# A change to a kernel

A Trainium2 kernel in Tile for eight cores. Each change is traced through the code before it is run; then its result is given, and at the end why.

## The inputs

From the reference program:

~~~python
D_MODEL = 2048
BATCH = 1
SEQ = 512
DEPTH = 1
PLE_DIM = 256
HEAD_DIM = 128
ATTN_HEADS = 8
RET_HEADS = 8
ATTN_WIDTH = ATTN_HEADS * HEAD_DIM
RET_WIDTH = RET_HEADS * HEAD_DIM
MIX_WIDTH = ATTN_WIDTH + RET_WIDTH
IN_COLS = 3 * ATTN_WIDTH + 4 * RET_WIDTH
D_FF = -(-(8 * D_MODEL) // (3 * 256)) * 256
MOBA_BLOCK = 256
MOBA_TOPK = 3
MOBA_Q_CHUNK = 32
RET_CHUNK = 128
ROPE_THETA = 10000.0
RMS_EPS = 1e-6
NEG_INF = -1e30
kernel_name = "hymba_moba_retnet_hybrid_layer"
_drawn_inputs = setup_float32
def setup_float32(seed: int = 0) -> dict:
    key = jax.random.key(0)
    ks = jax.random.split(key, 20)
    f32 = jnp.float32
    nrm = lambda k, shape, fan: jax.random.normal(k, shape, f32) * (fan ** -0.5)
    gain = lambda k, shape: 1.0 + 0.05 * jax.random.normal(k, shape, f32)
    return {
        "x": jax.random.normal(ks[0], (BATCH, SEQ, D_MODEL), f32),
        "p": jax.random.normal(ks[1], (DEPTH, BATCH, SEQ, PLE_DIM), f32),
        "g_mix": gain(ks[2], (DEPTH, D_MODEL)),
        "w_in": nrm(ks[3], (DEPTH, D_MODEL, IN_COLS), D_MODEL),
        "q_norm": gain(ks[4], (DEPTH, HEAD_DIM)),
        "k_norm": gain(ks[5], (DEPTH, HEAD_DIM)),
        "g_ret": gain(ks[6], (DEPTH, RET_WIDTH)),
        "w_o": nrm(ks[7], (DEPTH, MIX_WIDTH, D_MODEL), MIX_WIDTH),
        "g_ffn": gain(ks[8], (DEPTH, D_MODEL)),
        "w_gate": nrm(ks[9], (DEPTH, D_MODEL, D_FF), D_MODEL),
        "w_up": nrm(ks[10], (DEPTH, D_MODEL, D_FF), D_MODEL),
        "w_down": nrm(ks[11], (DEPTH, D_FF, D_MODEL), D_FF),
        "g_ple": gain(ks[12], (DEPTH, D_MODEL)),
        "w_ple_gate": nrm(ks[13], (DEPTH, D_MODEL, D_MODEL), D_MODEL),
        "b_ple_gate": 0.01 * jax.random.normal(ks[14], (DEPTH, D_MODEL), f32),
        "w_ple_proj": nrm(ks[15], (DEPTH, PLE_DIM, D_MODEL), PLE_DIM),
    }
def setup_float32(seed=0):
    import zlib
    import numpy as np
    out = dict(_drawn_inputs(seed))
    spreads = {}
    factors = {'q_norm': 8.0, 'k_norm': 8.0, 'g_ret': 2.746, 'g_ple': 23.881, 'b_ple_gate': 200.0}
    for name, (base, spread) in spreads.items():
        noise = np.random.default_rng([zlib.crc32(name.encode()), seed]).standard_normal(out[name].shape)
        drawn = base * np.exp(spread * noise) if base else spread * noise
        out[name] = __import__('jax').numpy.asarray(drawn.astype(out[name].dtype))
    for name, factor in factors.items():
        out[name] = (out[name] * factor).astype(out[name].dtype)
    return out
def setup_inputs():
    return {k: jnp.asarray(v).astype(jnp.bfloat16) for k, v in setup_float32(0).items()}
~~~

## The kernel

This version passes the check below.

~~~python
import numpy as np
from concourse import bass, mybir
GROUPS = [list(range(8))]
ALL = ("core_a", "core_b", "hbm")
BF = mybir.dt.bfloat16
F32 = mybir.dt.float32
ACT = mybir.ActivationFunctionType
ALU = mybir.AluOpType
AXX = mybir.AxisListType.X
P = 128
NT = 4
EPS = 1e-6
NEG = -1e30
def input_shard_spec():
    return {
        "x": (None, None, ALL),
        "w_in": (None, None, ALL),
        "g_mix": (None, ALL),
        "w_o": (None, None, ALL),
        "w_gate": (None, None, ALL),
        "w_up": (None, None, ALL),
        "w_down": (None, ALL, None),
        "w_ple_gate": (None, None, ALL),
        "w_ple_proj": (None, None, ALL),
        "g_ffn": (None, ALL),
        "g_ple": (None, ALL),
        "b_ple_gate": (None, ALL),
        "g_ret": (None, ALL),
    }
def _rope_tables():
    pos = np.arange(512, dtype=np.float32)
    fa = np.power(np.float32(10000.0), -np.arange(0, 128, 2, dtype=np.float32) / np.float32(128))
    fr = np.power(np.float32(10000.0), -np.linspace(0.0, 1.0, 64, dtype=np.float32))
    out = []
    for f in (fa, fr):
        ang = (pos[:, None] * f[None, :].astype(np.float32)).astype(np.float32)
        out += [np.cos(ang), np.sin(ang)]
    tab = np.stack(out, axis=1).astype(np.float32)
    return np.ascontiguousarray(tab.reshape(NT, P, 4 * 64).transpose(1, 0, 2).reshape(P, -1))
def _consts():
    q = np.arange(P)
    mask = np.where(q[None, :] > q[:, None], np.float32(NEG), np.float32(0.0))
    h = np.arange(8, dtype=np.float32)
    lg = np.log(1.0 - np.power(2.0, -5.0 - h)).astype(np.float32)
    lg = np.broadcast_to(lg, (P, 8)).copy().view(np.uint16).view(mybir.dt.np(BF))
    return np.concatenate([np.concatenate([np.eye(P, dtype=np.float32), mask], axis=1).astype(mybir.dt.np(BF)), lg], axis=1)
def kernel(tc, ins, outs):
    nc = tc.nc
    v, s, pe, sp = nc.vector, nc.scalar, nc.tensor, nc.sync
    out = outs[0][0]
    x = ins["x"][0]
    rope_d = nc.inline_tensor(_rope_tables(), name="rope_tab")
    const_d = nc.inline_tensor(_consts(), name="const_tab")
    from contextlib import ExitStack
    with ExitStack() as es:
        wp = es.enter_context(tc.sbuf_pool(name="weights", bufs=1))
        wsh = es.enter_context(tc.sbuf_pool(name="wshared", bufs=16))
        cp = es.enter_context(tc.sbuf_pool(name="consts", bufs=1))
        w1 = es.enter_context(tc.sbuf_pool(name="work1", bufs=1))
        wk = es.enter_context(tc.sbuf_pool(name="work", bufs=2))
        bg = es.enter_context(tc.sbuf_pool(name="big", bufs=10))
        ps = es.enter_context(tc.psum_pool(name="psum", bufs=8))
        def big(shape, dt=BF):
            return bg.tile(shape, dt, name="big", tag="big")
        def bank(dt=F32):
            return ps.tile([P, 512 if dt == F32 else 1024], dt, name="bank", tag="bank")
        order = [[("x", 0), ("x", 1), ("z", 0), ("z", 1), ("x", 2), ("mix", 0)], [("z", 2), ("x1", 0), ("mix", 1)], [("x1", 1), ("z", 3), ("mix", 2)],
                 [("rs", 0)], [("x1", 2), ("x2", 0), ("mix", 3)], [("rs", 1)], [("x1", 3), ("o", 0), ("x2", 1)], [("rs", 2)],
                 [("o", 1), ("x2", 2)], [("aa", 0), ("aa", 1), ("xh", 0), ("xh", 1), ("o", 2), ("o", 3)]]
        opened = {}
        def open_next():
            if not order or order[0][0][0] == "rs":
                return
            dsts = [[big([P, 8, {"o": 256, "mix": 256, "aa": 128, "z": 128, "xh": 128 + 2 * t}.get(kind, 258)], F32 if kind == "z" else BF)
                     for _ in range(2 if (kind, t) == ("x", 2) else 1)] for kind, t in order[0]]
            cm = tc.collective(replica_groups=GROUPS, shared_outs=[d_[:] for dst in dsts for d_ in dst], sems=len(dsts))
            cc = cm.__enter__()
            for key, dst, sem in zip(order[0], dsts, cc.sems):
                opened[key] = [cm, cc, dst, sem, 0]
        def send(kind, t, *srcs):
            e = opened[kind, t]
            how = {"rearrange": "R p S f -> S p R f"} if kind in ("aa", "z") else {"repeat": "R p f -> S p R f"}
            e[4] = sum(e[1].remote_dma_broadcast_einops(d_[:], src, remote_sem=e[3], **how) for d_, src in zip(e[2], srcs))
        def recv(kind, t):
            cm, cc, dst, sem, inc = opened.pop((kind, t))
            cc.wait_inc(sem, inc, acquire=[d_[:] for d_ in dst])
            if not opened:
                cm.__exit__(None, None, None)
                order.pop(0)
                open_next()
            return dst if len(dst) > 1 else dst[0]
        def gather(kind, t, src):
            send(kind, t, src)
            return recv(kind, t)
        def reduce_scatter(t, dst, src):
            assert order.pop(0) == [("rs", t)]
            with tc.collective(replica_groups=GROUPS, shared_outs=[dst], shared_ins=[src], sems=1) as cc:
                (recv,) = cc.sems
                inc = cc.remote_dma_broadcast_einops(dst, src, remote_sem=recv, reduce="R p S n -> S p n", op=ALU.add)
                cc.wait_inc(recv, inc, acquire=[dst], acquire_for_writing=[src])
            open_next()
        xown = cp.tile([P, NT, 256], BF, name="xown")
        sp.dma_start(out=xown[:], in_=x.rearrange("(t p) c -> p t c", p=P))
        cst = cp.tile([P, 272], BF, name="cst")
        s.dma_start(out=cst[:], in_=const_d[:, :])
        gv = cp.tile([8, P], BF, name="gv")
        gvm = cp.tile([2, P], BF, name="gvm")
        sp.dma_start(out=gvm[:], in_=ins["g_mix"][0].rearrange("(k p) -> k p", p=P))
        warm_in = cp.tile([P, 1], F32, name="warm_in")
        v.memset(warm_in[:], 0.0)
        s.activation(warm_in[:], warm_in[:], ACT.Square)
        qkg = cp.tile([P, 2, P], BF, name="qkg")
        bple = cp.tile([P, 256], BF, name="bple")
        win = [wsh.tile([P, 7, P], BF, name="wsh", tag="wsh") for k in range(16)]
        wv = ins["w_in"][0].rearrange("(k p) (s c) -> k p s c", p=P, s=7)
        paced, win_dma = [], []
        SYNC = mybir.DependencyInfo(mybir.DependencyClass.Sync, mybir.DependencyReason.DATA)
        def load(dst, src, depth=5):
            i = sp.dma_start(out=dst, in_=src)
            i = getattr(i, "ins", i)
            if len(paced) >= depth:
                tc.add_manual_dep(i, paced[-depth].name, SYNC, reason="pace the bulk loads")
            paced.append(i)
            return i
        for k in range(16):
            win_dma.append(load(win[k][:], wv[k], 3 if k < 6 else 4))
            if k == 10:
                for r, n in enumerate(("g_ffn", "g_ple")):
                    sp.dma_start(out=gv[2 * r : 2 * r + 2, :], in_=ins[n][0].rearrange("(k p) -> k p", p=P))
                sp.dma_start(out=gv[4:5, :], in_=ins["g_ret"][:, :])
        rope = cp.tile([P, NT, 2, 2, 64], F32, name="rope")
        rope2 = rope[:].rearrange("p t a b f -> p (t a b f)")
        apid, vpid = s.partition_id(), v.partition_id()
        asend = {j: ((apid * 7 + j) & 7) * P for j in range(7)}
        vsend = {j: ((vpid * 7 + j) & 7) * P for j in (3, 4, 5, 6, 7)}
        arecv = {i: ((((apid + (i + 1)) >> 3) + i) & 7) * P for i in range(7)}
        vrecv = {i: ((((vpid + (i + 1)) >> 3) + i) & 7) * P for i in range(2)}
        wo = [wp.tile([P, 4, 256], BF, name=f"wo{i}") for i in range(4)]
        wgu = [wp.tile([P, 2, 704], BF, name=f"wgu{k}") for k in range(16)]
        decay = cp.tile([P, NT, P], F32, name="decay")
        def load_mid():
            i = load(rope2[:, 0:256], rope_d[:, 0:256], 4)
            tc.add_manual_dep(i, last_copy[0].name, SYNC, reason="these loads behind the first exchange of heads")
            sp.dma_start(out=qkg[:, 0, :], in_=ins["q_norm"][0].partition_broadcast(P))
            sp.dma_start(out=qkg[:, 1, :], in_=ins["k_norm"][0].partition_broadcast(P))
            wov = ins["w_o"][0].rearrange("(k p) c -> p k c", p=P)
            for i in range(4):
                load(wo[i][:], wov[:, 4 * i : 4 * i + 4, :], 4)
                if i == 1:
                    load(rope2[:, 256:512], rope_d[:, 256:512], 4)
            for a, n in enumerate(("w_gate", "w_up")):
                for k in range(16):
                    load(wgu[k][:, a, :], ins[n][0][k * P : (k + 1) * P, :], 4 + a)
            load(rope2[:, 512:1024], rope_d[:, 512:1024])
        wtl = [wp.tile([P, P], BF, name=f"wtl{k}") for k in range(16)]
        def build_tail(a):
            for k in range(16):
                nc.gpsimd.tensor_copy(wtl[k][:, 64 * a : 64 * a + 64], wgu[k][:, a, 640:704])
        rel = decay
        def build_rel():
            nc.gpsimd.iota(rel[:], [[-P, NT], [1, P]], base=P * (NT - 1), channel_multiplier=-1, allow_small_or_imprecise_dtypes=True)
            nc.gpsimd.affine_select(rel[:, NT - 1, :], rel[:, NT - 1, :], [[1, P]], ALU.is_ge, 1e6, base=0, channel_multiplier=-1)
        def build_decay():
            lg = cp.tile([P, 2], F32, name="lg")
            v.memset(lg[:, 1:2], -0.5 * float(np.log(128.0)))
            s.copy(lg[:, 0:1], cst[:, 256:272].bitcast(F32)[:, bass.ds(apid, 1)])
            s.activation(decay[:].rearrange("p a c -> p (a c)"), rel[:].rearrange("p a c -> p (a c)"), ACT.Exp, bias=lg[:, 1:2], scale=lg[:, 0:1])
        wd = {}
        wd5 = [wp.tile([P, 1024], BF, name=f"wd5_{g}") for g in range(2)]
        for g in range(2):
            nc.gpsimd.memset(wd5[g][64:128, :], 0.0)
        def load_late():
            for g in range(2):
                for k in range(6):
                    n = P if k < 5 else 64
                    w = wd5[g] if k == 5 else wsh.tile([P, 1024], BF, name="wsh", tag="wsh")
                    wd[k, g] = w
                    load(w[0:n, :], ins["w_down"][0][k * P : k * P + n, g * 1024 : (g + 1) * 1024])
            for i in range(4):
                w = wsh.tile([P, 4, 256], BF, name="wsh", tag="wsh")
                wpg.append(w)
                load(w[:], wpv[:, 4 * i : 4 * i + 4, :])
            load(bple[:], ins["b_ple_gate"][0].partition_broadcast(P))
            load(pin[:], ins["p"][0, 0].rearrange("(t p) c -> p t c", p=P))
            load(wpj[:], ins["w_ple_proj"][0].rearrange("(k p) c -> p k c", p=P))
        pin = cp.tile([P, NT, 256], BF, name="pin")
        wpj = wp.tile([P, 2, 256], BF, name="wpj")
        wpg = []
        wpv = ins["w_ple_gate"][0].rearrange("(k p) c -> p k c", p=P)
        idb = cst[:, 0:P]
        msk = cst[:, P : 2 * P]
        mcol = cp.tile([P, 1], BF, name="mcol")
        v.memset(mcol[:], 1.0 / 2048.0)
        onb = cp.tile([P, P], BF, name="onb")
        v.memset(onb[:], 1.0)
        gT = cp.tile([P, 7], F32, name="gT")
        gmix, gffn, gple, gret = gT[:, 0:2], gT[:, 2:4], gT[:, 4:6], gT[:, 6:7]
        def gains(lo, n, src):
            gp = bank(BF)
            pe.transpose(gp[:, 0:n], src[0:n, :], idb[0:n, 0:n])
            v.tensor_copy(gT[:, lo : lo + n], gp[:, 0:n])
        idf = cp.tile([P, P], F32, name="idf")
        ms = cp.tile([P, NT], F32, name="ms")
        rxs = cp.tile([P, NT], F32, name="rxs")
        rx = [rxs[:, i : i + 1] for i in range(NT)]
        hT = {}
        I32 = mybir.dt.int32
        def rsqrt(o, i, between=()):
            other = list(between)
            def gap():
                if other:
                    other.pop(0)()
            n = i.shape[1]
            h = wk.tile([P, 4], F32, name="nwh")
            y = wk.tile([P, 4], F32, name="nwy")
            y2 = wk.tile([P, 4], F32, name="nwz")
            hh, yy, zz = h[:, 0:n], y[:, 0:n], y2[:, 0:n]
            v.tensor_scalar(hh, i, EPS, -0.5, ALU.add, ALU.mult)
            gap()
            v.tensor_scalar(yy.bitcast(I32), hh.bitcast(I32), 1, -1, ALU.logical_shift_right, ALU.bitwise_xor)
            gap()
            v.tensor_scalar(yy.bitcast(I32), yy.bitcast(I32), float(0x9EF759E0), None, ALU.add)
            gap()
            for it in range(2):
                for c in range(n):
                    cc = slice(c, c + 1)
                    v.scalar_tensor_tensor(y2[:, cc], y[:, cc], h[:, cc], y[:, cc], ALU.mult, ALU.mult)
                gap()
                v.scalar_tensor_tensor(o if it == 1 else yy, zz, 1.5, yy, ALU.add, ALU.mult)
                if it == 0:
                    gap()
            while other:
                gap()
        def stage_x(t, after=None):
            pay = w1.tile([P, 258], BF, name=f"pay0_{t}")
            jk = wk.tile([P, 256], BF, name="jk0")
            tp = bank(BF)
            for b in range(2):
                pe.transpose(tp[:, b * P : (b + 1) * P], xown[:, t, b * P : (b + 1) * P], idb)
            if t == 0:
                gains(0, 2, gvm)
            s.activation(jk[:], xown[:, t, :], ACT.Square, scale=2048.0**-0.5, accum_out=ms[:, t : t + 1])
            for b in range(2):
                v.tensor_scalar(pay[:, b * P : (b + 1) * P], tp[:, b * P : (b + 1) * P], gmix[:, b : b + 1], None, ALU.mult)
            e = nc.gpsimd if after is not None else v
            i = e.tensor_copy(pay[:, 256:257], ms[:, t : t + 1])
            if after is not None:
                tc.add_manual_dep(getattr(i, "ins", i), after.name, SYNC, reason="this exchange behind the loads that come first")
            e.tensor_tensor(pay[:, 257:258], ms[:, t : t + 1], pay[:, 256:257], ALU.subtract)
            return pay
        def stat_x(m, t):
            for i in range(2):
                v.tensor_reduce(m[:, i : i + 1], hT[t + i][:, :, 256:258], mybir.AxisListType.XY, ALU.add)
        zall, zpay, last_copy = {}, {}, {}
        def own_slot(pf, start, j):
            at = pf[:, bass.ds(start, P)]
            return bass.AP(tensor=at.tensor, offset=at.offset, ap=[list(d) for d in at.ap], runtime_checks=at.runtime_checks,
                           dep_tracking_offset=pf[:, j * P : (j + 1) * P].offset)
        def stage_a(t):
            za, zb = bank(), bank()
            pay = big([P, 8, P], F32)
            zpay[t] = pay
            pf = pay[:].rearrange("p a b -> p (a b)")
            v.memset(own_slot(pf, vsend[7], 7), 0.0)
            for k in range(16):
                st, sp_ = k == 0, k == 15
                hk = hT[t][:, k // 2, (k % 2) * P : (k % 2 + 1) * P]
                pe.matmul(za[:, 0:512], hk, win[k][:, 0:4, :], start=st, stop=sp_)
                pe.matmul(zb[:, 0:384], hk, win[k][:, 4:7, :], start=st, stop=sp_)
                yield
            for j in (4, 0, 5, 1, 6, 2, 3):
                src = za[:, j * P : (j + 1) * P] if j < 4 else zb[:, (j - 4) * P : (j - 3) * P]
                if t == 0 and j > 2:
                    i = v.tensor_scalar(own_slot(pf, vsend[j], j), src, rx[t], None, ALU.mult)
                    last_copy[0] = getattr(i, "ins", i)
                else:
                    s.activation(own_slot(pf, asend[j], j), src, ACT.Copy, scale=rx[t])
            yield
            if t:
                send("z", t, pay[:])
            zall[t] = recv("z", t)
        qkT = [cp.tile([P, 4, P], BF, name=f"qkT{t}") for t in range(NT)]
        vv = [cp.tile([P, 2, P], BF, name=f"vv{t}") for t in range(NT)]
        mixall = {}
        def stage_b(t):
            z = zall[t][:].rearrange("p a b -> p (a b)")
            n = t + 1
            def sec(i, where=arecv):
                return z[:, bass.ds(where[i], P)]
            m2 = wk.tile([P, 2], F32, name="m2")
            jk = wk.tile([P, 2, P], BF, name="jk")
            za_s = w1.tile([P, 2, P], F32, name="za_s")
            za_r = w1.tile([P, 2, P], F32, name="za_r")
            ma_, mr_ = [w1.tile([P, 2, 2, 64], F32, name=f"mb{kind}") for kind in range(2)]
            zr_s = w1.tile([P, 2, P], F32, name="zr_s")
            for h in range(2):
                s.activation(jk[:, h, :], sec(h), ACT.Square, scale=128.0**-0.5, accum_out=m2[:, h : h + 1])
            s.copy(zr_s[:, 0, :], sec(3))
            s.copy(zr_s[:, 1, :], sec(4))
            s.copy(vv[t][:, 1, :], sec(5))
            s.copy(vv[t][:, 0, :], sec(2))
            zg = wk.tile([P, P], F32, name="zg")
            s.activation(zg[:], sec(6), ACT.Copy, scale=0.5)
            sl = wk.tile([P, P], F32, name="sl")
            s.activation(sl[:], zg[:], ACT.Tanh)
            qk = wk.tile([P, 4, P], BF, name="qk")
            def rope_steps(kind, z_, m_, dst, e):
                z4 = z_[:].rearrange("p h (a f) -> p (h a) f", a=2)
                m4 = m_[:].rearrange("p h a f -> p (h a) f")
                zz = z_[:].rearrange("p h (a f) -> p h a f", a=2)
                dd = dst.rearrange("p h (a f) -> p h a f", a=2)
                cos, sin = [rope[:, t, kind, i, :].unsqueeze(1).to_broadcast([P, 4, 64]) for i in range(2)]
                return [lambda: e.tensor_tensor(m4, z4, sin, ALU.mult), lambda: e.tensor_tensor(z4, z4, cos, ALU.mult),
                        lambda: e.tensor_tensor(dd[:, :, 0, :], zz[:, :, 0, :], m_[:, :, 1, :], ALU.subtract),
                        lambda: e.tensor_tensor(dd[:, :, 1, :], zz[:, :, 1, :], m_[:, :, 0, :], ALU.add)]
            steps = rope_steps(1, zr_s, mr_, qk[:, 2:4, :], nc.gpsimd)
            for step in steps[:3]:
                step()
            yield
            sqk = wk.tile([P, 2], F32, name="sqk")
            for h in range(2):
                v.tensor_tensor(za_s[:, h, :], sec(h, vrecv), qkg[:, h, :], ALU.mult)
            rsqrt(sqk[:], m2[:], rope_steps(0, za_s, ma_, za_r[:], v))
            for h in range(2):
                v.tensor_scalar(qk[:, h, :], za_r[:, h, :], sqk[:, h : h + 1], None, ALU.mult)
            rope_steps(1, zr_s, mr_, qk[:, 2:4, :], v)[3]()
            yield
            tp = bank(BF)
            for h in range(4):
                pe.transpose(tp[:, h * P : (h + 1) * P], qk[:, h, :], idb)
            v.tensor_copy(qkT[t][:].rearrange("p a b -> p (a b)"), tp[:, 0:512])
            yield
            R = bank()
            for j in range(n):
                pe.matmul(R[:, j * P : (j + 1) * P], qkT[j][:, 3, :], qkT[t][:, 2, :], start=True, stop=True)
            S = bank()
            for j in range(n):
                pe.matmul(S[:, j * P : (j + 1) * P], qkT[t][:, 0, :], qkT[j][:, 1, :], start=True, stop=j < t)
            pe.matmul(S[:, t * P : n * P], idb, msk, start=False, stop=True)
            nm = wk.tile([P, 2], F32, name="nm")
            v.tensor_reduce(nm[:, 0:1], S[:, 0 : n * P], AXX, ALU.max, negate=True)
            v.tensor_scalar(nm[:, 1:2], nm[:, 0:1], 128.0**-0.5, None, ALU.mult)
            pf = w1.tile([P, 512], F32, name="pf")
            l = wk.tile([P, 2], F32, name="l")
            s.activation(pf[:, 0 : n * P], S[:, 0 : n * P], ACT.Exp, bias=nm[:, 1:2],
                         scale=128.0**-0.5, accum_out=l[:, 0:1])
            pr = wk.tile([P, 512], BF, name="pr")
            v.tensor_tensor(pr[:, 0 : n * P], R[:, 0 : n * P],
                            decay[:, NT - n :, :].rearrange("p a b -> p (a b)"), ALU.mult)
            yield
            rr = bank()
            for j in range(n):
                pe.matmul(rr[:, 0:P], pr[:, j * P : (j + 1) * P], vv[j][:, 1, :], start=j == 0, stop=j == t)
            mr = wk.tile([P, 4], F32, name="mr")
            s.activation(jk[:, 0, :], rr[:, 0:P], ACT.Square, scale=128.0**-0.5, accum_out=mr[:, 0:1])
            v.reciprocal(l[:, 1:2], l[:, 0:1])
            pb = wk.tile([P, 512], BF, name="pb")
            v.tensor_scalar(pb[:, 0 : n * P], pf[:, 0 : n * P], l[:, 1:2], None, ALU.mult)
            yield
            pt = bank(BF)
            for j in range(n):
                pe.transpose(pt[:, j * P : (j + 1) * P], pb[:, j * P : (j + 1) * P], idb)
            pts = wk.tile([P, 512], BF, name="pts")
            s.copy(pts[:, 0 : n * P], pt[:, 0 : n * P])
            v.scalar_tensor_tensor(sl[:], sl[:], 1.0, zg[:], ALU.add, ALU.mult)
            rm = mr[:, 3:4]
            rsqrt(rm, mr[:, 0:1])
            ro = wk.tile([P, P], BF, name="ro")
            v.scalar_tensor_tensor(ro[:], rr[:, 0:P], rm, sl[:], ALU.mult, ALU.mult)
            yield
            aT = bank()
            for j in range(n):
                pe.matmul(aT[:, 0:P], vv[j][:, 0, :], pts[:, j * P : (j + 1) * P], start=j == 0, stop=j == t)
            rT = bank(BF)
            pe.transpose(rT[:, 0:P], ro[:], idb)
            mix = wk.tile([P, 2, P], BF, name="mix")
            v.tensor_copy(mix[:, 0, :], aT[:, 0:P])
            v.tensor_scalar(mix[:, 1, :], rT[:, 0:P], gret, None, ALU.mult)
            send("mix", t, mix[:].rearrange("p a b -> p (a b)"))
            yield
            mixall[t] = recv("mix", t)
        def stat_rows(t, sq, pay):
            st = bank()
            for b in range(2):
                pe.matmul(st[:, 0:1], sq[:, b, :], mcol[:], start=b == 0, stop=b == 1)
            v.tensor_copy(pay[:, 256:257], st[:, 0:1])
            v.tensor_tensor(pay[:, 257:258], st[:, 0:1], pay[:, 256:257], ALU.subtract)
        def token_scale(recv, name):
            m = wk.tile([P, 2], F32, name=name + "m")
            mh = wk.tile([P, 1], F32, name=name + "h")
            ml = wk.tile([P, 1], F32, name=name + "l")
            mb16 = wk.tile([P, 1], BF, name=name + "b")
            v.tensor_reduce(m[:, 0:1], recv[:, :, 256:258], mybir.AxisListType.XY, ALU.add)
            rsqrt(m[:, 1:2], m[:, 0:1])
            v.tensor_copy(mb16[:], m[:, 1:2])
            v.tensor_copy(mh[:], mb16[:])
            v.tensor_tensor(ml[:], m[:, 1:2], mh[:], ALU.subtract)
            dg = wk.tile([P, 2, P], BF, name=name + "g")
            v.tensor_scalar(dg[:, 0, :], idb, mh[:], None, ALU.mult)
            v.tensor_scalar(dg[:, 1, :], idb, ml[:], None, ALU.mult)
            def spread():
                rb = bank()
                for i in range(2):
                    pe.matmul(rb[:, 0:P], onb[:], dg[:, i, :], start=i == 0, stop=i == 1)
                o = wk.tile([P, P], F32, name=name + "d")
                v.tensor_copy(o[:], rb[:, 0:P])
                return o
            return spread
        x1o, x1all, rb2s, x2o, x2all = {}, {}, {}, {}, {}
        def stage_c(t):
            pay = wk.tile([P, 258], BF, name="pay2")
            sq = wk.tile([P, 2, P], BF, name="sq")
            xo = cp.tile([P, 256], F32, name=f"x1o{t}")
            x1o[t] = xo
            xcs = []
            for b in range(2):
                xc = bank()
                xcs.append(xc)
                cs = slice(b * P, (b + 1) * P)
                pe.matmul(xc[:, 0:P], xown[:, t, cs], idb, start=True, stop=False)
                for h in range(2):
                    for R in range(8):
                        k = h * 8 + R
                        pe.matmul(xc[:, 0:P], wo[k // 4][:, k % 4, cs], mixall[t][:, R, h * P : (h + 1) * P],
                                  start=False, stop=k == 15)
                s.activation(sq[:, b, :], xc[:, 0:P], ACT.Square)
                v.tensor_scalar(pay[:, cs], xc[:, 0:P], gffn[:, b : b + 1], None, ALU.mult)
                yield
            for b in range(2):
                s.copy(xo[:, b * P : (b + 1) * P], xcs[b][:, 0:P])
            yield
            stat_rows(t, sq, pay)
            x1all[t] = gather("x1", t, pay[:])
        hTs = [cp.tile([P, 6, P], BF, name=f"ffh{i}") for i in range(2)]
        for i in range(2):
            nc.gpsimd.memset(hTs[i][64:128, 5, :], 0.0)
        def stage_f(t):
            xa = x1all[t]
            G, Z = bank(), bank()
            def blocks(dst, j, w):
                for k in range(16):
                    pe.matmul(dst[:, j * P : (j + 1) * P], w(k),
                              xa[:, k // 2, (k % 2) * P : (k % 2 + 1) * P], start=k == 0, stop=k == 15)
            for j in range(4):
                blocks(G, j, lambda k: wgu[k][:, 0, j * P : (j + 1) * P])
                if j == 1:
                    spread = token_scale(xa, "rs1")
                if j == 3:
                    rs = spread()
                yield
            blocks(Z, 0, lambda k: wgu[k][:, 0, 512:640])
            rb2 = wk.tile([P, P], F32, name="rb2")
            v.scalar_tensor_tensor(rb2[:], rs[:], 0.5, rs[:], ALU.mult, ALU.mult)
            rb2s[t] = rb2
            h = hTs[t % 2]
            gs = w1.tile([P, 6, P], F32, name="gs")
            gf = gs[:].rearrange("p a b -> p (a b)")
            v.tensor_tensor(gs[:, 0:4, :], G[:].rearrange("p (a b) -> p a b", a=4), rs[:].unsqueeze(1).to_broadcast([P, 4, P]), ALU.mult)
            s.activation(gf[:, 0:512], gf[:, 0:512], ACT.Tanh, scale=0.5)
            yield
            blocks(Z, 1, lambda k: wgu[k][:, 1, 512:640])
            v.scalar_tensor_tensor(gf[:, 0:512], gf[:, 0:512], 1.0, G[:], ALU.add, ALU.mult)
            if t == NT - 1:
                v.tensor_tensor(gs[:, 0:4, :], gs[:, 0:4, :], rb2[:].unsqueeze(1).to_broadcast([P, 4, P]), ALU.mult)
            v.tensor_tensor(gs[:, 4, :], Z[:, 0:P], rs[:], ALU.mult)
            s.activation(gf[:, 512:640], gf[:, 512:640], ACT.Tanh, scale=0.5)
            yield
            for j in range(4):
                U = bank()
                blocks(U, 0, lambda k: wgu[k][:, 1, j * P : (j + 1) * P])
                if j == 0:
                    v.scalar_tensor_tensor(gf[:, 512:640], gf[:, 512:640], 1.0, Z[:, 0:P], ALU.add, ALU.mult)
                    if t == NT - 1:
                        v.tensor_tensor(gs[:, 4, :], gs[:, 4, :], rb2[:], ALU.mult)
                    v.tensor_tensor(h[:, 4, :], gf[:, 512:640], Z[:, P : 2 * P], ALU.mult)
                v.tensor_tensor(h[:, j, :], gf[:, j * P : (j + 1) * P], U[:, 0:P], ALU.mult)
                if j == 2:
                    v.scalar_tensor_tensor(gf[0:64, 640:768], gf[0:64, 640:768], 1.0, Z2[0:64, 0:P], ALU.add, ALU.mult)
                    if t == NT - 1:
                        v.tensor_tensor(gs[0:64, 5, :], gs[0:64, 5, :], rb2[0:64, :], ALU.mult)
                    v.tensor_tensor(h[0:64, 5, :], gf[0:64, 640:768], Z2[64:128, 0:P], ALU.mult)
                yield
                if j == 1:
                    Z2 = bank()
                    blocks(Z2, 0, lambda k: wtl[k][:])
                    v.tensor_tensor(gs[0:64, 5, :], Z2[0:64, 0:P], rs[0:64, :], ALU.mult)
                    s.activation(gf[0:64, 640:768], gf[0:64, 640:768], ACT.Tanh, scale=0.5)
                    yield
            last = t == NT - 1
            pay = [big([P, 8, P]) for g in range(2)] if last else big([P, 2048])
            for g in range(4):
                dn = bank()
                for j in range(4):
                    c = 8 * (g % 2) + 2 * j + g // 2 if last else g * 4 + j
                    for i, k in enumerate((4, 0, 1, 5, 2, 3)):
                        pe.matmul(dn[:, j * P : (j + 1) * P], wd[k, c // 8][:, (c % 8) * P : (c % 8 + 1) * P], h[:, k, :],
                                  start=i == 0, stop=i == 5)
                if last:
                    dst = pay[g // 2][:, 4 * (g % 2) : 4 * (g % 2) + 4, :].rearrange("p a b -> p (a b)")
                    v.tensor_copy(dst[:, 0:256], dn[:, 0:256])
                    s.copy(dst[:, 256:512], dn[:, 256:512])
                    if g % 2:
                        rsd[t, g // 2] = gather("aa", g // 2, pay[g // 2][:])
                else:
                    if g % 2:
                        v.tensor_copy(pay[:, g * 512 : (g + 1) * 512], dn[:])
                    else:
                        s.copy(pay[:, g * 512 : (g + 1) * 512], dn[:])
                    if g == 3:
                        r = wk.tile([P, 256], BF, name="rsd")
                        reduce_scatter(t, r[:], pay[:].rearrange("p (s n) -> p s n", s=8))
                        rsd[t] = r
                yield
        rsd = {}
        def stage_d(t):
            x2 = x1o[t]
            tm = wk.tile([P, 256], F32, name="tm")
            v.tensor_tensor(tm[:].rearrange("p (a b) -> p a b", a=2), rsd[t][:].rearrange("p (a b) -> p a b", a=2),
                            rb2s[t][:].unsqueeze(1).to_broadcast([P, 2, P]), ALU.mult)
            v.tensor_tensor(x2[:], x2[:], tm[:], ALU.add)
            x2o[t] = x2
            pay = wk.tile([P, 258], BF, name="pay4")
            sq = wk.tile([P, 2, P], BF, name="sq4")
            s.activation(sq[:].rearrange("p a b -> p (a b)"), x2[:], ACT.Square)
            v.tensor_tensor(pay[:, 0:256].rearrange("p (a b) -> p a b", a=2), x2[:].rearrange("p (a b) -> p a b", a=2),
                            gple.unsqueeze(2).to_broadcast([P, 2, P]), ALU.mult)
            yield
            stat_rows(t, sq, pay)
            x2all[t] = gather("x2", t, pay[:])
        def stage_d_last():
            t = NT - 1
            x2 = x1o[t]
            x2o[t] = x2
            sq = wk.tile([P, 2, P], BF, name="sq4")
            x2all[t] = []
            for b in range(2):
                pay = w1.tile([P, 128 + 2 * b], BF, name=f"pay5_{b}")
                cs = slice(b * P, (b + 1) * P)
                acc = bank()
                for R in range(8):
                    pe.matmul(acc[:, 0:P], idb, rsd[t, b][:, R, :], start=R == 0, stop=R == 7)
                v.tensor_tensor(x2[:, cs], x2[:, cs], acc[:, 0:P], ALU.add)
                s.activation(sq[:, b, :], x2[:, cs], ACT.Square)
                v.tensor_scalar(pay[:, 0:P], x2[:, cs], gple[:, b : b + 1], None, ALU.mult)
                if b == 1:
                    st = bank()
                    for i in range(2):
                        pe.matmul(st[:, 0:1], sq[:, i, :], mcol[:], start=i == 0, stop=i == 1)
                    v.tensor_copy(pay[:, 128:129], st[:, 0:1])
                    v.tensor_tensor(pay[:, 129:130], st[:, 0:1], pay[:, 128:129], ALU.subtract)
                yield
                x2all[t].append(gather("xh", b, pay[:]))
                yield
        def warm(n, src):
            w = bank()
            for _ in range(n):
                pe.matmul(w[:], idb, src, start=True, stop=True)
        proj = cp.tile([P, NT, 256], F32, name="proj")
        def stage_p(t):
            tp = bank(BF)
            for b in range(2):
                pe.transpose(tp[:, b * P : (b + 1) * P], pin[:, t, b * P : (b + 1) * P], idb)
            pT = wk.tile([P, 2, P], BF, name="pT")
            v.tensor_copy(pT[:].rearrange("p a b -> p (a b)"), tp[:, 0:256])
            yield
            pj = bank()
            for k in range(2):
                pe.matmul(pj[:, 0:256], pT[:, k, :], wpj[:, k, :], start=k == 0, stop=k == 1)
            v.tensor_scalar(proj[:, t, :], pj[:, 0:256], 0.5, None, ALU.mult)
        def stage_e(t):
            xa = x2all[t]
            m = wk.tile([P, 2], F32, name="me")
            v.tensor_reduce(m[:, 0:1], xa[:, :, 256:258], mybir.AxisListType.XY, ALU.add)
            rsqrt(m[:, 1:2], m[:, 0:1])
            yield
            xt = bank()
            for b in range(2):
                pe.transpose(xt[:, b * P : (b + 1) * P], x2o[t][:, b * P : (b + 1) * P], idf[:])
            pg = bank()
            for k in range(16):
                pe.matmul(pg[:, 0:256], xa[:, k // 2, (k % 2) * P : (k % 2 + 1) * P], wpg[k // 4][:, k % 4, :],
                          start=k == 0, stop=k == 15)
            yield
            pre = wk.tile([P, 256], F32, name="pre")
            v.scalar_tensor_tensor(pre[:], pg[:, 0:256], m[:, 1:2], bple[:], ALU.mult, ALU.add)
            s.activation(pre[:], pre[:], ACT.Tanh, scale=0.5)
            v.scalar_tensor_tensor(pre[:], pre[:], 1.0, proj[:, t, :], ALU.add, ALU.mult)
            po = wk.tile([P, 256], BF, name="po")
            v.tensor_tensor(po[:], pre[:], xt[:, 0:256], ALU.add)
            oa = gather("o", t, po[:])
            if t < 2:
                store(t, oa)
            else:
                late[t] = oa
        late = {}
        def store(t, oa):
            return sp.dma_start(out=out[t * P : (t + 1) * P, :], in_=oa[:].rearrange("p r f -> p (r f)"))
        def stage_e_last():
            t = NT - 1
            xt = bank()
            for b in range(2):
                pe.transpose(xt[:, b * P : (b + 1) * P], x2o[t][:, b * P : (b + 1) * P], idf[:])
            xs = wk.tile([P, 256], F32, name="xs")
            s.copy(xs[:], xt[:, 0:256])
            pg = [bank(), bank()]
            pre = wk.tile([P, 256], F32, name="pre")
            po = wk.tile([P, 256], BF, name="po")
            m = wk.tile([P, 2], F32, name="me")
            yield
            def gate(b, c):
                for R in range(8):
                    k = 2 * R + b
                    pe.matmul(pg[c][:, 0:P], x2all[t][b][:, R, 0:P], wpg[k // 4][:, k % 4, c * P : (c + 1) * P],
                              start=b == 0 and R == 0, stop=b == 1 and R == 7)
            gate(0, 0)
            gate(0, 1)
            yield
            v.tensor_reduce(m[:, 0:1], x2all[t][1][:, :, 128:130], mybir.AxisListType.XY, ALU.add)
            rsqrt(m[:, 1:2], m[:, 0:1])
            gate(1, 0)
            gate(1, 1)
            for c in range(2):
                cs = slice(c * P, (c + 1) * P)
                v.scalar_tensor_tensor(pre[:, cs], pg[c][:, 0:P], m[:, 1:2], bple[:, cs], ALU.mult, ALU.add)
                s.activation(pre[:, cs], pre[:, cs], ACT.Tanh, scale=0.5)
            for c in range(2):
                cs = slice(c * P, (c + 1) * P)
                v.scalar_tensor_tensor(pre[:, cs], pre[:, cs], 1.0, proj[:, t, cs], ALU.add, ALU.mult)
            for c in range(2):
                cs = slice(c * P, (c + 1) * P)
                i = v.tensor_tensor(po[:, cs], pre[:, cs], xs[:, cs], ALU.add)
            oa = gather("o", t, po[:])
            j = store(2, late[2])
            tc.add_manual_dep(getattr(j, "ins", j), getattr(i, "ins", i).name, SYNC, reason="this store behind the last exchange")
            store(t, oa)
        def run(g, n=1):
            for _ in range(n):
                next(g, None)
        with tc.manual_schedule(engines={mybir.EngineType.PE, mybir.EngineType.DVE, mybir.EngineType.Activation, mybir.EngineType.Pool, mybir.EngineType.SP}):
            c = [stage_c(t) for t in range(NT)]
            d = [stage_d(t) for t in range(NT)]
            e = [stage_e(t) for t in range(NT)]
            f = [stage_f(t) for t in range(NT)]
            open_next()
            b = [stage_b(t) for t in range(NT)]
            d[NT - 1] = stage_d_last()
            pays = {0: stage_x(0)}
            send("x", 0, pays[0][:])
            pays[1] = stage_x(1)
            send("x", 1, pays[1][:])
            hT[0], hT[1] = recv("x", 0), recv("x", 1)
            pays[2], pays[3] = stage_x(2, win_dma[11]), stage_x(3, win_dma[11])
            send("x", 2, pays[2][:], pays[3][:])
            warm(6, xown[:, 0:2, :])
            build_rel()
            v.tensor_copy(idf[:], idb)
            mx = wk.tile([P, 2], F32, name="mx")
            stat_x(mx, 0)
            rsqrt(rxs[:, 0:2], mx[:])
            build_decay()
            a = [stage_a(t) for t in range(NT)]
            run(a[0], 4)
            for n in (2, 2, 2, 3, 3):
                run(a[0], n)
                run(a[1])
            run(a[0])
            load_mid()
            send("z", 0, zpay[0][:])
            hT[2], hT[3] = recv("x", 2)
            mx2 = wk.tile([P, 2], F32, name="mx")
            stat_x(mx2, 2)
            rsqrt(rxs[:, 2:4], mx2[:])
            run(a[0])
            run(a[1], 3)
            gains(2, 5, gv)
            run(a[1], 8)
            run(b[0], 2)
            run(a[1])
            run(a[2], 4)
            run(b[0])
            run(a[1])
            run(a[2], 1)
            run(b[0])
            run(a[2], 2)
            run(b[0])
            run(a[2], 2)
            run(b[0])
            run(a[2], 3)
            run(b[0])
            run(b[1], 2)
            run(a[2], 4)
            run(b[0])
            run(a[2])
            run(a[3], 3)
            run(c[0], 3)
            run(a[3])
            run(c[0])
            run(b[1])
            run(a[2])
            run(a[3], 2)
            run(b[1])
            run(a[3], 3)
            run(b[1])
            run(a[3], 1)
            run(b[1])
            run(a[3], 1)
            load_late()
            p_ = [stage_p(t) for t in range(NT)]
            def weave(g, plan):
                for i in range(15):
                    run(g)
                    for x_ in plan.get(i, ()):
                        x_() if callable(x_) else run(x_)
            B1, B2, B3 = b[1], b[2], b[3]
            C1, C2, C3 = c[1], c[2], c[3]
            D0, D1, D2, D3 = d
            E0, E1, E2, E3 = e
            A3 = a[3]
            weave(f[0], {0: [B1, A3, A3, A3], 1: [A3, A3, A3, B1], 2: [lambda: build_tail(0), C1, C1, C1], 3: [C1], 4: [A3, lambda: build_tail(1)],
                         5: [B2, B2], 8: [B2], 9: [B2], 10: [B2], 11: [B2], 12: [B2], 13: [B2]})
            weave(f[1], {0: [B3], 1: [B3], 3: [C2, C2, C2], 4: [C2, B3], 5: [B3], 6: [B3, D0], 8: [B3], 9: [D0], 10: [B3], 12: [B3]})
            weave(f[2], {1: [p_[0]], 3: [C3, C3, C3], 4: [C3, p_[0]], 5: [E0], 6: [E0, D1], 7: [E0], 9: [D1, p_[1]],
                         11: [p_[1], p_[2]], 12: [p_[2], p_[3]], 13: [E1, p_[3]]})
            weave(f[3], {0: [E1], 1: [E1], 6: [D2], 9: [D2], 12: [E2]})
            E3 = stage_e_last()
            run(D3)
            run(E2)
            run(D3)
            run(D3)
            run(D3, 2)
            run(E3)
            run(E2)
            run(E3)
            warm(4, wo[0][:, 0:2, :])
            run(E3)
~~~

## The check

Each version is built for the chip and then run in the instruction-level simulator with its race detector on. The run must end, and the outputs must be finite and agree with the reference within bounds. A version can fail by a data race, a semaphore race, a deadlock, NaN or inf, wrong values, a read of memory that it has not written, or a refusal by the build. The simulator fills memory that was never written with NaN and refuses most reads of bytes that still belong to an earlier tile. Tile gives a tile its slot at its first write; tiles of one tag take their slots in the order in which the code first writes them, while other ready work may be reordered; a deadlock over slots is found when the kernel is built.

## Change 1, to the kernel above

~~~diff
--- before.py
+++ after.py
@@ -66,12 +66,12 @@
             return ps.tile([P, 512 if dt == F32 else 1024], dt, name="bank", tag="bank")
         order = [[("x", 0), ("x", 1), ("z", 0), ("z", 1), ("x", 2), ("mix", 0)], [("z", 2), ("x1", 0), ("mix", 1)], [("x1", 1), ("z", 3), ("mix", 2)],
                  [("rs", 0)], [("x1", 2), ("x2", 0), ("mix", 3)], [("rs", 1)], [("x1", 3), ("o", 0), ("x2", 1)], [("rs", 2)],
-                 [("o", 1), ("x2", 2)], [("aa", 0), ("aa", 1), ("xh", 0), ("xh", 1), ("o", 2), ("o", 3)]]
+                 [("o", 1), ("x2", 2)], [("aa", 0), ("aa", 1), ("xh", 0), ("xh", 1), ("st", 3), ("o", 2), ("o", 3)]]
         opened = {}
         def open_next():
             if not order or order[0][0][0] == "rs":
                 return
-            dsts = [[big([P, 8, {"o": 256, "mix": 256, "aa": 128, "z": 128, "xh": 128 + 2 * t}.get(kind, 258)], F32 if kind == "z" else BF)
+            dsts = [[big([P, 8, {"o": 256, "mix": 256, "aa": 128, "z": 128, "xh": 128, "st": 1}.get(kind, 258)], F32 if kind in ("z", "st") else BF)
                      for _ in range(2 if (kind, t) == ("x", 2) else 1)] for kind, t in order[0]]
             cm = tc.collective(replica_groups=GROUPS, shared_outs=[d_[:] for dst in dsts for d_ in dst], sems=len(dsts))
             cc = cm.__enter__()
@@ -489,16 +489,17 @@
             last = t == NT - 1
             pay = [big([P, 8, P]) for g in range(2)] if last else big([P, 2048])
             for g in range(4):
-                dn = bank()
+                dns = [bank(), bank()] if last else [bank()] * 2
                 for j in range(4):
+                    dn = dns[j // 2]
                     c = 8 * (g % 2) + 2 * j + g // 2 if last else g * 4 + j
                     for i, k in enumerate((4, 0, 1, 5, 2, 3)):
                         pe.matmul(dn[:, j * P : (j + 1) * P], wd[k, c // 8][:, (c % 8) * P : (c % 8 + 1) * P], h[:, k, :],
                                   start=i == 0, stop=i == 5)
                 if last:
                     dst = pay[g // 2][:, 4 * (g % 2) : 4 * (g % 2) + 4, :].rearrange("p a b -> p (a b)")
-                    v.tensor_copy(dst[:, 0:256], dn[:, 0:256])
-                    s.copy(dst[:, 256:512], dn[:, 256:512])
+                    v.tensor_copy(dst[:, 0:256], dns[0][:, 0:256])
+                    s.copy(dst[:, 256:512], dns[1][:, 256:512])
                     if g % 2:
                         rsd[t, g // 2] = gather("aa", g // 2, pay[g // 2][:])
                 else:
@@ -534,7 +535,7 @@
             sq = wk.tile([P, 2, P], BF, name="sq4")
             x2all[t] = []
             for b in range(2):
-                pay = w1.tile([P, 128 + 2 * b], BF, name=f"pay5_{b}")
+                pay = w1.tile([P, 128], BF, name=f"pay5_{b}")
                 cs = slice(b * P, (b + 1) * P)
                 acc = bank()
                 for R in range(8):
@@ -542,14 +543,16 @@
                 v.tensor_tensor(x2[:, cs], x2[:, cs], acc[:, 0:P], ALU.add)
                 s.activation(sq[:, b, :], x2[:, cs], ACT.Square)
                 v.tensor_scalar(pay[:, 0:P], x2[:, cs], gple[:, b : b + 1], None, ALU.mult)
+                send("xh", b, pay[:])
+                yield
                 if b == 1:
                     st = bank()
                     for i in range(2):
                         pe.matmul(st[:, 0:1], sq[:, i, :], mcol[:], start=i == 0, stop=i == 1)
-                    v.tensor_copy(pay[:, 128:129], st[:, 0:1])
-                    v.tensor_tensor(pay[:, 129:130], st[:, 0:1], pay[:, 128:129], ALU.subtract)
-                yield
-                x2all[t].append(gather("xh", b, pay[:]))
+                    ms3 = w1.tile([P, 1], F32, name="ms3")
+                    v.tensor_copy(ms3[:], st[:, 0:1])
+                    send("st", t, ms3[:])
+                x2all[t].append(recv("xh", b))
                 yield
         def warm(n, src):
             w = bank()
@@ -580,6 +583,8 @@
             for k in range(16):
                 pe.matmul(pg[:, 0:256], xa[:, k // 2, (k % 2) * P : (k % 2 + 1) * P], wpg[k // 4][:, k % 4, :],
                           start=k == 0, stop=k == 15)
+                if t == 2 and k == 9:
+                    yield
             yield
             pre = wk.tile([P, 256], F32, name="pre")
             v.scalar_tensor_tensor(pre[:], pg[:, 0:256], m[:, 1:2], bple[:], ALU.mult, ALU.add)
@@ -588,11 +593,7 @@
             po = wk.tile([P, 256], BF, name="po")
             v.tensor_tensor(po[:], pre[:], xt[:, 0:256], ALU.add)
             oa = gather("o", t, po[:])
-            if t < 2:
-                store(t, oa)
-            else:
-                late[t] = oa
-        late = {}
+            store(t, oa)
         def store(t, oa):
             return sp.dma_start(out=out[t * P : (t + 1) * P, :], in_=oa[:].rearrange("p r f -> p (r f)"))
         def stage_e_last():
@@ -615,10 +616,10 @@
             gate(0, 0)
             gate(0, 1)
             yield
-            v.tensor_reduce(m[:, 0:1], x2all[t][1][:, :, 128:130], mybir.AxisListType.XY, ALU.add)
-            rsqrt(m[:, 1:2], m[:, 0:1])
             gate(1, 0)
             gate(1, 1)
+            v.tensor_reduce(m[:, 0:1], recv("st", t)[:], mybir.AxisListType.XY, ALU.add)
+            rsqrt(m[:, 1:2], m[:, 0:1])
             for c in range(2):
                 cs = slice(c * P, (c + 1) * P)
                 v.scalar_tensor_tensor(pre[:, cs], pg[c][:, 0:P], m[:, 1:2], bple[:, cs], ALU.mult, ALU.add)
@@ -628,10 +629,8 @@
                 v.scalar_tensor_tensor(pre[:, cs], pre[:, cs], 1.0, proj[:, t, cs], ALU.add, ALU.mult)
             for c in range(2):
                 cs = slice(c * P, (c + 1) * P)
-                i = v.tensor_tensor(po[:, cs], pre[:, cs], xs[:, cs], ALU.add)
+                v.tensor_tensor(po[:, cs], pre[:, cs], xs[:, cs], ALU.add)
             oa = gather("o", t, po[:])
-            j = store(2, late[2])
-            tc.add_manual_dep(getattr(j, "ins", j), getattr(i, "ins", i).name, SYNC, reason="this store behind the last exchange")
             store(t, oa)
         def run(g, n=1):
             for _ in range(n):
@@ -716,20 +715,21 @@
             D0, D1, D2, D3 = d
             E0, E1, E2, E3 = e
             A3 = a[3]
-            weave(f[0], {0: [B1, A3, A3, A3], 1: [A3, A3, A3, B1], 2: [lambda: build_tail(0), C1, C1, C1], 3: [C1], 4: [A3, lambda: build_tail(1)],
-                         5: [B2, B2], 8: [B2], 9: [B2], 10: [B2], 11: [B2], 12: [B2], 13: [B2]})
-            weave(f[1], {0: [B3], 1: [B3], 3: [C2, C2, C2], 4: [C2, B3], 5: [B3], 6: [B3, D0], 8: [B3], 9: [D0], 10: [B3], 12: [B3]})
-            weave(f[2], {1: [p_[0]], 3: [C3, C3, C3], 4: [C3, p_[0]], 5: [E0], 6: [E0, D1], 7: [E0], 9: [D1, p_[1]],
-                         11: [p_[1], p_[2]], 12: [p_[2], p_[3]], 13: [E1, p_[3]]})
-            weave(f[3], {0: [E1], 1: [E1], 6: [D2], 9: [D2], 12: [E2]})
+            weave(f[0], {0: [B1, A3, A3, A3], 1: [A3, A3, A3, B1], 2: [lambda: build_tail(0), C1, C1, C1], 3: [C1], 4: [A3, lambda: build_tail(1), B2, B2],
+                         8: [B2], 9: [B2], 11: [B2], 12: [B2], 13: [B2, B2]})
+            weave(f[1], {0: [B3], 1: [B3], 3: [C2, C2, C2], 4: [C2, B3], 6: [B3], 8: [p_[0]], 9: [p_[0]], 11: [B3, D0], 12: [B3, D0], 13: [B3, B3]})
+            weave(f[2], {0: [E0], 1: [E0], 2: [E0], 3: [C3, C3, C3], 4: [C3], 7: [p_[1]], 8: [p_[1]],
+                         11: [D1, p_[2]], 12: [D1, p_[2]], 13: [p_[3]], 14: [p_[3]]})
+            weave(f[3], {0: [E1], 1: [E1], 2: [E1], 4: [D2], 6: [D2], 12: [E2]})
             E3 = stage_e_last()
             run(D3)
             run(E2)
             run(D3)
             run(D3)
-            run(D3, 2)
+            run(E2)
+            run(D3)
+            run(E3)
             run(E3)
             run(E2)
+            run(D3)
             run(E3)
-            warm(4, wo[0][:, 0:2, :])
-            run(E3)
~~~

### Trace

1. The diff in order.
- `order`: the last group gains `("st", 3)`, so seven keys and seven semaphores.
- `dsts`: `xh` becomes 128 wide for both halves; `st` is `[P, 8, 1]` F32, tag `big`.
- `stage_f`: for t = 3, each `g` uses two banks, `dns[0]` and `dns[1]`.
- `stage_d_last`: `pay5_1` shrinks to 128, send and receive are split, and `ms3` `[P, 1]` F32 goes out under `st`.
- `stage_e`: an extra yield at `k == 9` for t = 2; `store` is now unconditional and `late` is gone.
- `stage_e_last`: gates come before the statistic, which reads `recv("st", t)`; the late store and its manual dep go.
- Schedule: all four weaves and the tail are re-timed, and `warm(4, …)` goes.

2. Run counts per generator: b 8 (send mix in 7, receive in 8), a 18, c 4, d 2, p 2, e 3 (E2 now 4), f 15, D3 5. Before the weaves b[1] stands at 2+4 = 6, a[3] at 3+1+2+3+1+1 = 11, and c[0] is finished. f runs 1–4 are G, 5–6 Z, 7–8 U, 9 Z2, 10–11 U, 12–15 `dn`; weave index i is run i+1.

3. Is any `send` made before its group opens, or `reduce_scatter` before its group is at the head?
- f[0]: B1 runs 7 and 8 at i = 0, 1 receive mix 1 and open `x1 1, z 3, mix 2`. C1 ends at 3. A3 goes 14, 17, then 18 at i = 4. B2 takes 2 at i = 4, then 8, 9, 11, 12, and two at 13: total 8, so mix 2 is received at 13. At i = 14 `order.pop(0) == [("rs", 0)]` holds.
- f[1]: C2 ends at 4. B3 runs at 0, 1, 4, 6, 11, 12, 13, 13: eight. D0 at 11 and 12. The group empties at 13, and rs 1 at 14 holds.
- f[2]: E0 at 0, 1, 2 receives o 0; C3 ends at 4; D1 at 11, 12 receives x2 1. rs 2 at 14 holds.
- f[3]: E1 at 0, 1, 2; D2 at 4, 6. The last group opens at i = 6, ahead of the first `gather("aa", …)` at i = 12.
Every key is open when used.

4. Are moved reads fed? E0 run 3 reads `proj[:, 0]`, written by p_[0] run 2 at f[1] i = 9. p_[1] finishes at f[2] i = 8, before E1. p_[2] and p_[3] finish at i = 12 and 14. `rb2s[0]` is read by D0 in f[1]; the third `rb2` is first written in f[2] i = 4. `rb2s[1]` is read by D1 in f[2], and its slot is rewritten in f[3] i = 4. D2 reads `rb2s[2]` from the other slot. The two `rsd` slots follow the same alternation. B2 begins after B1 has ended, so the single-slot `za_s` and `zr_s` are free. `build_tail(1)` still precedes the Z2 blocks at i = 8.

5. Does `big` with ten slots hold the last group? When it opens, live tiles are x1all[3], x2all[2], perhaps o 1 until its store completes: 3 + 7 = 10, which fits. Then `pay[0]` and `pay[1]` of f[3] are wanted. o 1 is freed by a store depending on nothing later. The last reader of x1all[3] is the U block with j = 3 at i = 10, ahead of the first `dn` copy at i = 11. So 2 + 7 + 2 = 11 with o 1 gone, less x1all[3], is 10. It fits exactly, and both releases come from earlier work. Earlier groups peak near seven. The `st` tile needs 32 bytes in a slot sized to 4128.

6. New PSUM use. For t = 3, j = 0, 1 write columns 0:256 of `dns[0]`; j = 2, 3 write columns 256:512 of `dns[1]`. The copies read exactly those columns, so no unwritten column is read, and vector and scalar now read separate banks. For t < 3, `[bank()] * 2` is one tile, and `dn` after the loop is that tile, fully written.

7. Can `bank` deadlock in the tail? E2 run 2 takes `xt` and `pg`, held until run 4. D3 run 3 takes `acc`, run 4 `st`; E3 run 1 takes `xt`, run 2 the two `pg`. That is seven banks even if none were freed, of eight. Older ones (`dns`, the first `acc`) are read by instructions earlier in the engines' order. In the weaves, G, Z, a U, `rr` and one or two short tiles are the most at once.

8. Does splitting E2's `pg` accumulation break it? k = 0 to 9, then D3's `acc` group with its own start, then k = 10 to 15. The Trainium skill says a first matmul clears the written bits only in the bank it targets; `acc` is a different live tile, hence another bank, so `pg` keeps its bits.

9. Who writes the statistic? `st[:, 0:1]` is the product of both `sq` halves with 1/2048; `ms3` is its F32 copy, and `send("st", t, ms3[:])` with `"R p f -> S p R f"` fills `[P, 8, 1]`, both sides F32. The `XY` reduction over eight ranks gives the mean square; the former high and low bf16 columns are not missed, since F32 carries the value whole. `recv("st", t)` uses its own semaphore and comes before the read. No remaining line reads columns 128:130.

10. Tail order: D3 run 1 sends xh 0; E2 run 2; D3 run 2 receives it; D3 run 3 sends xh 1; E2 run 3; D3 run 4 sends st, then receives xh 1; E3 runs 1 and 2 use `x2all[3][0]`; E2 run 4 exchanges o 2 and stores; D3 run 5 ends; E3 run 3 uses `x2all[3][1]`, receives st, exchanges o 3. On every core each send precedes the wait it feeds and the order is identical, so no circle forms. E3 run 1 transposes both halves of `x2o[3]`; the second was written in D3 run 3. The group closes at o 3.

11. `pre`, `po` and `me`: E3 calls tile() before E2 does for `pre`, but slots follow first writes, E2 run 4 then E3 run 3, with two slots. `store(2, oa)` follows the acquire of o 2; the removed manual dep only delayed that store. The removed `warm` wrote a bank nobody read.

12. The riskiest new access is the group of seven `big` tiles together with the two `pay` tiles; the early last read of x1all[3] at i = 10 closes it. Seven semaphores in one group is one more than elsewhere, and nothing printed limits it. No fault is found; the forecast is a pass.

Verdict before the run: it passes the check (chance of passing: 86 in 100).

### Result

The version passed the check.

## Why change 1 passed

A near version read memory that it had not written, or went out of bounds:

~~~text
concourse.bass_interp.WorkerFailure: Worker process crashed during simulation: 1 (exit code 1), 2 (exit code 1), 3 (exit code 1), 4 (exit code 1), 5 (exit code 1), 6 (exit code 1), 7 (exit code 1), 8 (exit code 1)
Worker 1 raised RuntimeError: Attempt to read data for sbuf tensor proj_230 (id: 87) accessed memory that's uninitialized
(The other workers' errors are in this exception's `raised`, and on stderr.)
~~~

From that version to this one:

~~~diff
--- before.py
+++ after.py
@@ -718,6 +718,6 @@
             weave(f[0], {0: [B1, A3, A3, A3], 1: [A3, A3, A3, B1], 2: [lambda: build_tail(0), C1, C1, C1], 3: [C1], 4: [A3, lambda: build_tail(1), B2, B2],
                          8: [B2], 9: [B2], 11: [B2], 12: [B2], 13: [B2, B2]})
-            weave(f[1], {0: [B3], 1: [B3], 3: [C2, C2, C2], 4: [C2, B3], 6: [B3], 11: [B3, D0], 12: [B3, D0], 13: [B3, B3]})
-            weave(f[2], {0: [E0], 1: [E0, p_[0]], 2: [E0], 3: [C3, C3, C3], 4: [C3], 6: [p_[0]], 7: [p_[1]], 8: [p_[1]],
+            weave(f[1], {0: [B3], 1: [B3], 3: [C2, C2, C2], 4: [C2, B3], 6: [B3], 8: [p_[0]], 9: [p_[0]], 11: [B3, D0], 12: [B3, D0], 13: [B3, B3]})
+            weave(f[2], {0: [E0], 1: [E0], 2: [E0], 3: [C3, C3, C3], 4: [C3], 7: [p_[1]], 8: [p_[1]],
                          11: [D1, p_[2]], 12: [D1, p_[2]], 13: [p_[3]], 14: [p_[3]]})
             weave(f[3], {0: [E1], 1: [E1], 2: [E1], 4: [D2], 6: [D2], 12: [E2]})
~~~

The place most easily broken is `proj`. `stage_e(t)` reads `proj[:, t, :]` in its last run, and only the second run of `stage_p(t)` writes it, through `v.tensor_scalar(proj[:, t, :], …)`. The generators are traced in the order in which `weave` steps them, so a read placed ahead of its writer has no earlier write to depend on. That rule comes from the code, and the message supplies the consequence: a read of `proj_230` that is "uninitialized".

In the near version E0 stands at f[2] indices 0, 1 and 2, while `p_[0]` stands at 1 and 6. E0's third run, at 2, therefore reads `proj[:, 0, :]` four indices before its write at 6. The message names the tensor but not the reading instruction; that run is the only one that fits, since p_[1] (7, 8), p_[2] (11, 12) and p_[3] (13, 14) all finish before E1, E2 and E3 read.

The passing version moves both steps of `p_[0]` to f[1]: `8: [p_[0]], 9: [p_[0]]`. All of f[1] precedes f[2], so the slice is written before E0 starts.

The ten `big` slots also hold: `x1all[3]` is last read at f[3] index 10, before the first `pay` copy at 11.

On a chip. No chip run of this version is shown, and a pass in the simulator leaves that open.

The trace in hindsight. The forecast was right. Step 4 decided it: it places the write of `proj[:, 0]` at f[1] index 9 and the read in E0's third run, which is f[2] index 2.

Step 5 is false in "Earlier groups peak near seven": the first group alone opens seven tiles (two for `("x", 2)`), and `zpay[0]` and `zpay[1]` join them before its `("x", 2)` is received, so nine by that step's own way of counting, still within ten.

Step 10 is false in "E3 runs 1 and 2 use `x2all[3][0]`": run 1 transposes `x2o` only, and run 2 holds `gate(0, 0)` and `gate(0, 1)`.

Step 7 is false in "G, Z, a U, `rr` and one or two short tiles are the most at once": `G` is last read in run 6 of `stage_f`, before the first `U` in run 7, `Z` is last read in run 7, and `rr` is first written at index 11 of f[0] and f[1], after both; the eight banks still suffice.

The pass settles the doubt about seven semaphores in one group and the slot count.

To carry over. When a schedule of generators is re-timed, find for each moved consumer the run of the producer that writes each slice it reads, and check that this run stands earlier in the traced order.
